# A change to a kernel

A Trainium2 kernel in Tile. Each change is traced through the code before it is run; then its result is given, and at the end why.

## The inputs

From the reference program:

~~~python
D_MODEL = 1024
BATCH = 1
SEQ = 1024
DEPTH = 1
CTX_LEN = 256
GRID_W = 64
D_F = D_MODEL // 2
N_FG = 4
FG = D_F // N_FG
D_M = D_MODEL // 2
N_H = 4
DH = D_M // N_H
CHUNK = 64
CONV_K = 3
N_GATE_KINDS = 4
FORGET_BIAS_LO = 3.0
FORGET_BIAS_HI = 6.0
N_BRANCH = 2
N_EXPERTS = 16
CAP_FACTOR = 2
D_FF_E = D_MODEL
EPS = 1e-6
OFF_F = 0
OFF_QK = OFF_F + D_F
OFF_V = OFF_QK + 2 * D_M
OFF_O = OFF_V + D_M
OFF_G = OFF_O + D_M
OFF_BR = OFF_G + N_GATE_KINDS * N_H
IN_COLS = OFF_BR + N_BRANCH * D_MODEL
kernel_name = 'hybrid_fourier_mlstm_ec_block'
_drawn_inputs = setup_inputs
def setup_inputs(seed: int = 0) -> dict:
    key = jax.random.key(seed)
    ks = jax.random.split(key, 20)
    nrm = jax.random.normal
    forget = jnp.linspace(FORGET_BIAS_LO, FORGET_BIAS_HI, N_H)
    zeros_h = jnp.zeros((N_H,))
    gate_base = jnp.stack([zeros_h, forget, zeros_h, forget])
    return {
        'x': nrm(ks[0], (BATCH, SEQ, D_MODEL), jnp.float32),
        'c': nrm(ks[1], (BATCH, D_MODEL), jnp.float32),
        'ctx': nrm(ks[2], (BATCH, CTX_LEN, D_MODEL), jnp.float32),
        'c_ctx': nrm(ks[3], (D_MODEL,), jnp.float32),
        'w_ada': nrm(ks[4], (DEPTH, D_MODEL, 6 * D_MODEL), jnp.float32) * (0.5 * D_MODEL ** -0.5),
        'b_ada': nrm(ks[5], (DEPTH, 6 * D_MODEL), jnp.float32) * 0.02,
        'g_norm1': 1.0 + 0.02 * nrm(ks[6], (DEPTH, D_MODEL), jnp.float32),
        'w_in': nrm(ks[7], (DEPTH, D_MODEL, IN_COLS), jnp.float32) * D_MODEL ** -0.5,
        'b_gates': gate_base[None] + 0.1 * nrm(ks[8], (DEPTH, N_GATE_KINDS, N_H), jnp.float32),
        'w_conv': nrm(ks[9], (DEPTH, CONV_K, CONV_K, 2 * D_M), jnp.float32) * (1.0 / CONV_K),
        'w_fourier': nrm(ks[10], (DEPTH, D_F, D_MODEL), jnp.float32) * D_F ** -0.5,
        'w_mlstm': nrm(ks[11], (DEPTH, D_M, D_MODEL), jnp.float32) * D_M ** -0.5,
        'w_out': nrm(ks[12], (DEPTH, D_MODEL, D_MODEL), jnp.float32) * D_MODEL ** -0.5,
        'g_norm2': 1.0 + 0.02 * nrm(ks[13], (DEPTH, D_MODEL), jnp.float32),
        'w_router': nrm(ks[14], (DEPTH, D_MODEL, N_EXPERTS), jnp.float32) * D_MODEL ** -0.5,
        'w_gate_e': nrm(ks[15], (DEPTH, N_EXPERTS, D_MODEL, D_FF_E), jnp.float32) * D_MODEL ** -0.5,
        'w_up_e': nrm(ks[16], (DEPTH, N_EXPERTS, D_MODEL, D_FF_E), jnp.float32) * D_MODEL ** -0.5,
        'w_down_e': nrm(ks[17], (DEPTH, N_EXPERTS, D_FF_E, D_MODEL), jnp.float32) * D_FF_E ** -0.5,
        'g_final': 1.0 + 0.02 * nrm(ks[18], (D_MODEL,), jnp.float32),
    }
def setup_inputs(seed=0):
    import zlib
    import numpy as np
    out = dict(_drawn_inputs(seed))
    spreads = {}
    factors = {'ctx': 7.632,
     'c_ctx': 6.975,
     'b_ada': 3.786,
     'g_norm1': 8.0,
     'g_norm2': 8.0,
     'g_final': 2.906}
    for name, (base, spread) in spreads.items():
        noise = np.random.default_rng([zlib.crc32(name.encode()), seed]).standard_normal(out[name].shape)
        drawn = base * np.exp(spread * noise) if base else spread * noise
        out[name] = __import__('jax').numpy.asarray(drawn.astype(out[name].dtype))
    for name, factor in factors.items():
        out[name] = (out[name] * factor).astype(out[name].dtype)
    return out
~~~

## The kernel

This version passes the check below. Parts that the changes do not touch are left out, as marked.

~~~python
import math
from contextlib import ExitStack
from functools import partial
import numpy as np
import concourse.bass as bass
import concourse.tile as tile
from concourse import mybir
from concourse._compat import with_exitstack
F32 = mybir.dt.float32
F32R = mybir.dt.float32r
BF16 = mybir.dt.bfloat16
I32 = mybir.dt.int32
AF = mybir.ActivationFunctionType
ALU = mybir.AluOpType
AX = mybir.AxisListType
PSUM = bass.MemoryType.PSUM
DRAM = bass.MemoryType.DRAM
D = 1024
T = 1024
TC = 256
NH = 4
DH = 128
NE = 16
CAP = 128
EPS = 1e-6
NEG = -1e30
KSCALE = float(np.float32(DH ** -0.5))
C_ID, C_SEL2, C_ONE, C_COS, C_SIN, C_MF, C_MB, C_TRI, C_IOTA, C_TOK, C_S16 = (
    0, 128, 130, 258, 386, 514, 642, 770, 898, 1026, 1042)
C_N = 1058
C_EARLY = 258
OFFP = 128.0
@with_exitstack
def hybrid_block(ctx: ExitStack, tc: tile.TileContext, I, out, taps=None):
# ... lines 35 to 37 left out
    class Engine:
        def __init__(self, eng):
            self.eng, self.last = eng, None
        def __getattr__(self, name):
            def call(*a, **k):
                r = getattr(self.eng, name)(*a, **k)
                if self in keep:
                    if self.last is not None:
                        after(r, self.last)
                    self.last = r
                return r
            return call
    def keep_order(*engines):
        keep[:] = engines
        for e in engines:
            e.last = None
    def after(a, b):
        tc.add_manual_dep(a.ins, b.ins.name,
                          mybir.DependencyInfo(mybir.DependencyClass.NoSync, mybir.DependencyReason.DATA),
                          reason="order")
    V, A, PE = Engine(nc.vector), Engine(nc.scalar), Engine(nc.tensor)
    SP, G = Engine(nc.sync), nc.gpsimd
    def tap(name, ap, idx=None):
        if name in taps:
            t = taps[name]
            SP.dma_start(t if idx is None else t[idx], ap)
    pool = lambda name, bufs, **kw: ctx.enter_context(tc.tile_pool(name=name, bufs=bufs, **kw))
    cp = pool("cp", 1)
# ... lines 66 to 71 left out
    def nm(s):
        n_uid[0] += 1
        return f"{s}_{n_uid[0]}"
    SLOTS = dict(X=(16, 4096), s4=(12, 4224), row=(6, 5120), pad=(2, 4752), wr=(2, 4224), wq=(2, 4224), wh=(3, 4096), wl=(2, 4096), wx=(1, 4096))
    def slot(tag):
        def get(shape, dt=F32, n=tag):
            return sp.tile(shape, dt, name=nm(n), tag=tag, bufs=SLOTS[tag][0])
        return get
    xs_, s4, row, padt, wr_, wq_, wh_, wl_, wx_ = (
        slot(t) for t in ("X", "s4", "row", "pad", "wr", "wq", "wh", "wl", "wx"))
    whi = lambda shape, dt=F32R: wh_(shape, dt)
    n_lo, n_wr = [0], [0]
    def wr(shape, dt=F32, n="wr"):
        n_wr[0] += 1
        return (wr_, wq_)[n_wr[0] % 2](shape, dt, n)
    def wlo(shape, dt=F32R):
        n_lo[0] += 1
        return (wl_, wl_, wx_)[n_lo[0] % 3](shape, dt)
    def mm(n="mm"):
        return pm.tile([128, 512], F32, name=nm(n), tag="mm", bufs=4)
    def ml(n="ml"):
        return pl.tile([128, 512], F32, name=nm(n), tag="ml", bufs=4)
    def small(shape, n, dt=F32, bufs=2):
        return sm.tile(shape, dt, name=nm(n), tag=n, bufs=bufs)
    def stg(shape, dt=F32):
        return sm.tile(shape, dt, name=nm("stg"), tag="stg", bufs=2)
    def split(hi, lo, src):
        a = A.copy(hi, src)
        return a, V.tensor_sub(lo, src, hi.bitcast(F32))
    def mm3(o, ah, al, bh, bl, start, stop):
        PE.matmul(o, ah, bh, start=start, stop=False)
        PE.matmul(o, ah, bl, start=False, stop=False)
        PE.matmul(o, al, bh, start=False, stop=stop)
    side = []
    def spawn(g, wait=0):
        side.append([g, wait])
    def tick(n=1):
        for _ in range(n):
            for e in list(side):
                if e[1] > 0:
                    e[1] -= 1
                elif next(e[0], "end") == "end":
                    side.remove(e)
    def drain(*names):
        while side:
            tick()
    cst = cp.tile([128, C_N], F32, name="cst")
    ccr = cp.tile([128, 8, 2], F32, name="ccr")
    SP.dma_start(ccr, I["cc"])
    vec = cp.tile([128, 16 + 8 + 72], F32, name="vec")
# ... lines 122 to 131 left out
    trib, oneb = cp.tile([128, 128], BF16, name="trib"), cp.tile([128, 128], BF16, name="oneb")
    G.memset(oneb, 1.0)
    eps = cp.tile([128, 1], F32, name="eps")
    V.memset(eps, EPS)
    cs = cp.tile([128, 8, 32], F32, name="cs")
    V.memset(cs, 0.0)
    A.activation(cs[:, :, 0:2], ccr, AF.Silu)
    def rms_cols(acc, rs):
        m = acc.shape[-1] // 128
        p = ml("ssq")
        for i in range(m):
            PE.matmul(p[:, i:i + 1], acc[:, 128 * i:128 * i + 128], ones[:, 0:1], start=True, stop=True)
        A.activation(rs[:, 0:m], p[:, 0:m], AF.Sqrt, bias=eps, scale=1.0 / D)
        V.reciprocal(rs[:, 0:m], rs[:, 0:m])
    def rms_rows(rs, m):
        p = ml("rb")
        for i in range(m):
            PE.matmul(p[:, 128 * i:128 * i + 128], rs[:, i:i + 1].to_broadcast([128, 128]), ident,
                      start=True, stop=True)
        return p[:, 0:128 * m]
    def keep_warm(n):
        p = ml("fill")
        for _ in range(n):
            PE.matmul(p, oneb, oneb[:, None, :].to_broadcast([128, 4, 128]), start=True, stop=True)
    shc = cp.tile([128, 8, 2, 2], F32, name="shc")
    gsc = cp.tile([128, 8, 2], F32, name="gsc")
    Hh, Hl = [], []
    WARM = [36, 6, 6, 6, 4]
    k0w = []
    def wk0(i):
        r = wr([128, 2, 384])
        SP.dma_start(r, I["wk0"][i])
        k0w.append(r)
    adaw = {}
    def ada1_load(dc):
        adaw[dc] = []
        for kh in range(2):
            r = xs_([128, 4, 256], n="ada")
            SP.dma_start(r, I["ada1"][dc, kh])
            adaw[dc] += [r[:, i, :] for i in range(4)]
    def ada1(dc, ks=range(8)):
        if 0 in ks:
            adap[dc] = ml("ada")
        for k in ks:
            j = k % 4
            PE.matmul(adap[dc][32 * j:32 * j + 32, 0:256], cs[:, k, :], adaw[dc][k], start=(k < 4), stop=(k >= 4),
                      tile_position=(0, 32 * j))
    def ada1_copy(dc):
        adar[dc] = stg([128, 256])
        A.copy(adar[dc], adap[dc][:, 0:256])
    def ada1_cols(dc):
        p, R = adap.pop(dc), adar.pop(dc)
        for kd in range(2):
            PE.matmul(p[:, 256 + 2 * kd:258 + 2 * kd], R[:, 128 * kd:128 * kd + 128], sel2, start=True, stop=True)
        b = bada.rearrange("p (a b) -> p a b", b=8)[:, :, dc:dc + 1]
        V.tensor_add(shc[:, dc], p[:, 256:260].rearrange("p (a b) -> p a b", b=2), b.to_broadcast([128, 2, 2]))
        V.tensor_scalar(gsc[:, dc, :], shc[:, dc, 1, :], 1.0, gn1[:, dc:dc + 1], op0=ALU.add, op1=ALU.mult)
    def h_mul(dc, s=slice(0, T), r=None):
        V.tensor_mul(xt[dc][:, s], xt[dc][:, s], rb[:, s] if r is None else r)
    def h_prep(dc, s=slice(0, T)):
        if dc == len(Hh):
            Hh.append(xs_([128, T], F32R, "Hh"))
            Hl.append(xs_([128, T], F32R, "Hl"))
        A.activation(xt[dc][:, s], xt[dc][:, s], AF.Identity, bias=shc[:, dc, 0, 0:1], scale=gsc[:, dc, 0:1])
        split(Hh[dc][:, s], Hl[dc][:, s], xt[dc][:, s])
        tap("hx", xt[dc][:, s], (dc, slice(0, 128), s))
    def k0_split(i):
        k0h[i], k0l[i] = whi([128, 2, 384]), wlo([128, 2, 384])
        split(k0h[i], k0l[i], k0w[i])
    def k0_part(dc, hs=(0, 1), pss=range(3)):
        uh, ul = k0h[dc // 2], k0l[dc // 2]
        kk = dc % 2
        for ps in pss:
            for (g, h), o in zip(g1, acc_k):
                if h in hs:
                    PE.matmul(o, (uh, ul, uh)[ps][:, kk, 128 * g:128 * g + 128],
                              (Hh, Hh, Hl)[ps][dc][:, 512 * h:512 * h + 512],
                              start=(dc == 0 and ps == 0), stop=(dc == 7 and ps == 2))
    g1 = [(g, h) for g in range(3) for h in range(2)]
    half = [slice(0, 512), slice(512, 1024)]
    adap, adar, k0h, k0l = {}, {}, {}, {}
    rs = [small([128, 4], "rs") for _ in range(2)]
    SP.dma_start(cst[:, 0:C_EARLY], I["cst"][:, 0:C_EARLY])
    xt = [s4([128, T], n="xt") for _ in range(8)]
    rb = row([128, T], n="rb")
    acc = row([128, T], n="acc")
    def x_load(h):
        for k in range(8):
            SP.dma_start(xt[k][:, half[h]], I["xT"][k][:, half[h]])
    x_load(0)
    ada1_load(0)
    wk0(0)
    ada1_load(1)
    x_load(1)
    ada1_load(2)
    wk0(1)
    ada1_load(3)
    keep_order(V, A, PE)
    sq = [{}, {}]
    def square(h, k):
        sq[h][k] = acc[:, half[h]] if k == 0 else (whi, stg)[k % 2]([128, 512], F32)
        A.activation(sq[h][k], xt[k][:, half[h]], AF.Square)
    def add(h, k):
        V.tensor_add(acc[:, half[h]], acc[:, half[h]], sq[h][k])
    square(0, 0)
    for k in range(1, 8):
        square(0, k)
        add(0, k)
    A.activation(rs[0][:, 0:1], eps, AF.Sqrt)
    keep_warm(WARM[0])
    ada1(0, range(4))
    rms_cols(acc[:, half[0]], rs[0])
    ada1(0, range(4, 8))
    ada1_load(4)
    ada1_copy(0)
    r = rms_rows(rs[0], 4)
    h_mul(0, half[0], r)
    ada1_cols(0)
    h_mul(1, half[0], r)
    h_mul(2, half[0], r)
    k0_split(0)
    for k in range(8):
        sq[1][k] = acc[:, half[1]] if k == 0 else (row if k < 5 else stg if k == 7 else whi)([128, 512], F32)
    sx = [xt[k][:, half[1]] for k in range(8)]
    def square(k):
        A.activation(sq[1][k], sx[k], AF.Square)
    def plus(e, a, b):
        e.tensor_add(sq[1][a], sq[1][a], sq[1][b])
    for k in range(3):
        G.tensor_mul(sq[1][k], sx[k], sx[k])
        if k:
            plus(G, 0, k)
    keep_warm(WARM[1])
    h_prep(0, half[0])
    A.copy(rb[:, half[0]], r)
    acc_k = [mm("k0") for _ in range(4)] + [ml("k0") for _ in range(2)]
    ada1(1, range(4))
    k0_part(0, (0,))
    ada1(1, range(4, 8))
    ada1_load(5)
    square(3)
    square(4)
    ada1_copy(1)
    keep_warm(WARM[2])
    V.tensor_mul(sq[1][5], sx[5], sx[5])
    ada1_cols(1)
    plus(V, 3, 4)
    plus(V, 3, 5)
    h_prep(1, half[0])
    square(6)
    square(7)
    plus(V, 0, 3)
    plus(V, 6, 7)
    plus(V, 0, 6)
    keep_warm(WARM[3])
    k0_part(1, (0,))
    ada1(2)
    ada1_load(6)
    k0h[1], k0l[1] = whi([128, 2, 384]), wlo([128, 2, 384])
    split(k0h[1], k0l[1], k0w[1])
    ada1_copy(2)
    rms_cols(acc[:, half[1]], rs[1])
    ada1_cols(2)
    r = rms_rows(rs[1], 4)
    h_mul(0, half[1], r)
    h_prep(2, half[0])
    h_mul(1, half[1], r)
    h_prep(0, half[1])
    keep_warm(WARM[4])
    k0_part(2, (0,))
    h_mul(2, half[1], r)
    h_prep(1, half[1])
    ada1(3)
    ada1_load(7)
    ada1_copy(3)
    k0_part(0, (1,))
    ada1_cols(3)
    h_prep(2, half[1])
    A.copy(rb[:, half[1]], r)
    k0_part(1, (1,))
    h_mul(3)
    ada1(4)
    ada1_copy(4)
    h_prep(3)
    k0_part(2, (1,))
    ada1_cols(4)
    h_mul(4)
    wk0(2)
    cxt = []
    Ch = [s4([128, 4, TC], F32R, "Ch") for _ in range(2)]
    Cl = [s4([128, 4, TC], F32R, "Cl") for _ in range(2)]
    accc = row([128, TC], n="accc")
    def ctx_load():
        for i in range(2):
            t = row([128, 4, TC], n="cxt")
            SP.dma_start(t, I["ctxT"][i])
            cxt.extend([t[:, j, :] for j in range(4)])
    def ctx_squares(ks):
        for k in ks:
            q = accc if k == 0 else padt([128, TC], n="sq")
            A.activation(q, cxt[k], AF.Square)
            if k:
                V.tensor_add(accc, accc, q)
    def ctx_h(k):
        V.tensor_mul(cxt[k], cxt[k], rbc)
        A.activation(cxt[k], cxt[k], AF.Identity, bias=shc[:, k, 0, 1:2], scale=gsc[:, k, 1:2])
        split(Ch[k // 4][:, k % 4, :], Cl[k // 4][:, k % 4, :], cxt[k])
    W = {}
    def fetch(name, src, shape):
        r = wr(shape)
        SP.dma_start(r, src)
        wh, wl = whi(shape), wlo(shape)
        split(wh, wl, r)
        W[name] = (wh, wl)
    for dc in range(3, 8):
        if dc == 3:
            ctx_load()
        if dc == 4:
            wk0(3)
        if dc == 5:
            SP.dma_start(cst[:, C_EARLY:C_N], I["cst"][:, C_EARLY:C_N])
        if dc + 2 < 8:
            ada1(dc + 2)
            ada1_copy(dc + 2)
        if dc + 2 < 8:
            h_mul(dc + 2)
        k0_part(dc, pss=range(1))
        if dc + 2 < 8:
            ada1_cols(dc + 2)
        if dc + 1 < 8:
            h_prep(dc + 1)
        if dc in (3, 5):
            k0_split(dc // 2 + 1)
        if 3 <= dc <= 6:
            ctx_squares(range(2 * dc - 6, 2 * dc - 4))
        k0_part(dc, pss=range(1, 3))
        if dc == 6:
            rms_cols(accc, rs[0])
            fetch(("w", 7), I["wt"][7], [128, 8, 128])
    rbc = row([128, TC], n="rbc")
    A.copy(rbc, rms_rows(rs[0], 2))
    keep_order()
    qkD = dr.tile([128, 8, 8, 128], F32, name="qkD")
    ktD = dr.tile([128, 10, 4, 128], F32, name="ktD")
    vD = [dr.tile([128, 516], F32, name=f"vD{t}") for t in range(10)]
    def k_tok(src, nt, t0, h):
        st = s4([128, nt, 128], n="ktok")
        for b in range(0, nt, 4):
            m = min(4, nt - b)
            p = ml("ktr")
            for j in range(m):
                PE.transpose(p[:, 128 * j:128 * j + 128], src[:, 128 * (b + j):128 * (b + j) + 128], ident)
            A.copy(st[:, b:b + m, :], p[:, :128 * m].rearrange("p (a b) -> p a b", b=128))
            yield
        SP.dma_start(ktD[:, t0:t0 + nt, h, :], st)
    def conv_x(ti, pad):
        ca = s4([128, 16, 64], n="ca")
        caf = ca.rearrange("p r c -> p (r c)")
        for j in range(9):
            src = pad[:, j // 3:j // 3 + 16, j % 3:j % 3 + 64]
            w = wcv[:, 9 * ti + j:9 * ti + j + 1]
            if j == 0:
                V.tensor_scalar(ca, src, w, None, op0=ALU.mult)
            else:
                V.scalar_tensor_tensor(ca, src, w, ca, op0=ALU.mult, op1=ALU.add)
            if j in (2, 5):
                yield
        A.activation(caf, caf, AF.Silu)
        SP.dma_start(qkD[:, :, ti, :], caf.rearrange("p (t j) -> p t j", j=128))
        tap("qk", caf, ti)
        if ti >= 4:
            spawn(k_tok(caf, 8, 2, ti - 4), 2)
        yield
    def conv_c(h, pad):
        ti = 4 + h
        ca = s4([128, 256], n="ca")
        V.tensor_scalar(ca, pad[:, 0:256], wcv[:, 9 * ti + 3:9 * ti + 4], None, op0=ALU.mult)
        for j in (1, 2):
            V.scalar_tensor_tensor(ca, pad[:, j:j + 256], wcv[:, 9 * ti + 3 + j:9 * ti + 4 + j], ca,
                                   op0=ALU.mult, op1=ALU.add)
        A.activation(ca, ca, AF.Silu)
        spawn(k_tok(ca, 2, 0, h), 2)
        yield
    convs = []
    def conv_run():
        while True:
            if convs:
                c = convs.pop(0)
                if c is None:
                    return
                yield from c
            else:
                yield
    def pad_x(get=padt):
        pad = get([128, 18, 66], n="pad")
        G.memset(pad, 0.0)
        return pad
    def pad_fill(pad, h, o):
        A.copy(pad[:, 1 + 8 * h:9 + 8 * h, 1:65], o.rearrange("p (r c) -> p r c", c=64))
    for g in range(3):
        pad = pad_x() if g < 2 else None
        if g < 2:
            for h in range(2):
                pad_fill(pad, h, acc_k[2 * g + h])
            convs.append(conv_x(4 + g, pad))
    spawn(conv_run())
    G.tensor_copy(trib, triS)
    def px_half(name, h, o):
        wh, wl = W[name]
        s = slice(512 * h, 512 * h + 512)
        for k in range(8):
            mm3(o, wh[:, k, :], wl[:, k, :], Hh[k][:, s], Hl[k][:, s], k == 0, k == 7)
    pad2 = pad_x(row)
    for h in range(2):
        pad_fill(pad2, h, acc_k[4 + h])
    convs.append(conv_x(6, pad2))
    padc = []
    def ctx_k(name, h):
        wh, wl = W[name]
        o = mm("pc")
        for k in range(8):
            mm3(o[:, :256], wh[:, k, :], wl[:, k, :], Ch[k // 4][:, k % 4, :], Cl[k // 4][:, k % 4, :],
                k == 0, k == 7)
        if h == 0:
            padc.append(row([128, 4, 258], n="padc"))
            G.memset(padc[0][:, :, 0:258:257], 0.0)
        A.copy(padc[0][:, h, 1:257], o[:, :256])
        convs.append(conv_c(h, padc[0][:, h, :]))
    def qk_tile(name, ti):
        pad = pad_x(row if ti == 7 else padt)
        for h in range(2):
            o = mm("px")
            px_half(name, h, o)
            pad_fill(pad, h, o)
            if h == 1:
                convs.append(conv_x(ti, pad))
            tick()
    vgh, vgl = {}, {}
    def vg_fetch(hf):
        for i in range(2):
            r = wr([128, 4, 264])
            SP.dma_start(r, I["wvg"][hf, i])
            get = (s4, row)[hf]
            vgh[hf, i], vgl[hf, i] = get([128, 4, 264], F32R, "vgh"), get([128, 4, 264], F32R, "vgl")
            c, d = split(vgh[hf, i].rearrange("p a b -> p (a b)"), vgl[hf, i].rearrange("p a b -> p (a b)"),
                         r.rearrange("p a b -> p (a b)"))
            if hf == 0:
                after(c, A.last)
                after(d, V.last)
# ... lines 481 to 495 left out
    def vg_tile(hf, t):
        o = mm("vg")
        for k in range(8):
            if t < 2:
                a, b = (z[k // 4][:, k % 4, 128 * t:128 * t + 128] for z in (Ch, Cl))
            else:
                a, b = (z[k][:, 128 * (t - 2):128 * (t - 2) + 128] for z in (Hh, Hl))
            mm3(o[:, :264], a, b, vgh[hf, k // 4][:, k % 4, :], vgl[hf, k // 4][:, k % 4, :], k == 0, k == 7)
        if len(vts) % 4 == 0:
# ... lines 505 to 507 left out
        vts.append(vt)
        A.copy(vt[:, :, 0:128], o[:, 0:256].rearrange("p (a b) -> p a b", b=128))
        A.copy(Gt[:, t, 8 * hf:8 * hf + 8], o[:, 256:264])
        SP.dma_start(vD[t][:, 258 * hf:258 * hf + 258], vt.rearrange("p a b -> p (a b)"))
    vs = []
# ... lines 513 to 520 left out
    for h in range(4):
        if h < 3:
            ctx_k(("c", h), h)
        else:
            ctx_k(("w", 7), 3)
        if h == 0:
# ... lines 527 to 545 left out
    rD = dr.tile([8, 8, 128], F32, name="rD")
    dD = dr.tile([8, 8, 128], F32, name="dD")
    def row_store(dst, d, src):
        SP.dma_start(dst[:, 4 * d:4 * d + 4, :].rearrange("t r j -> r t j"),
                     src[:, 256:1280].rearrange("r (t j) -> r t j", j=128))
    dnD = dr.tile([2, 4, 10], F32, name="dnD")
    def rows():
        V.tensor_add(Gt, Gt, bg[:, None, :].to_broadcast([128, 10, 16]))
        for d in range(2):
            A.activation(ls[:, :, d, :], g5[:, :, d, 1, :], AF.Abs)
        A.activation(ls, ls, AF.Exp, scale=-1.0)
        A.activation(ls, ls, AF.Ln, bias=1.0)
        G.memset(zc, 1.0)
        G.memset(zc[0:32, 0:1], 0.0)
        G.memset(zc[32:64, 127:128], 0.0)
        yield
        IR, FR = row([64, 1280], n="IR"), row([64, 1280], n="FR")
        for t0 in (0, 4, 8):
# ... lines 564 to 572 left out
            for j in range(m):
                PE.transpose(p[:, 128 * j:128 * j + 128], gp[:, j].rearrange("p a b c -> p (a b c)"), ident)
            A.copy(IR[:, 128 * t0:128 * (t0 + m)], p[0:64, :128 * m])
            A.copy(FR[:, 128 * t0:128 * (t0 + m)], p[64:128, :128 * m])
        yield
        cum, mr = row([64, 1280], n="cum"), row([64, 1280], n="mr")
        V.tensor_tensor_scan(mr[0:32, :], FR[0:32, :], IR[0:32, :], 0.0, op0=ALU.add, op1=ALU.max)
        V.tensor_tensor_scan(mr[32:64, 255::-1], FR[32:64, 255::-1], IR[32:64, 255::-1], 0.0,
                             op0=ALU.add, op1=ALU.max)
        V.tensor_tensor_scan(mr[32:64, 1279:255:-1], FR[32:64, 1279:255:-1], IR[32:64, 1279:255:-1],
                             mr[32:64, 0:1], op0=ALU.add, op1=ALU.max)
        yield
        for t in range(10):
            s = slice(128 * t, 128 * t + 128)
            V.tensor_tensor_scan(cum[0:32, s], zc[0:32, :], FR[0:32, s], 0.0, op0=ALU.mult, op1=ALU.add)
            sr = slice(128 * t + 127, 128 * t - 1 if t else None, -1)
            V.tensor_tensor_scan(cum[32:64, sr], zc[32:64, ::-1], FR[32:64, sr], 0.0, op0=ALU.mult, op1=ALU.add)
            if t == 4:
                yield
# ... lines 592 to 605 left out
        for d in range(2):
            row_store(rD, d, IR[32 * d:32 * d + 4])
        A.activation(RT2[0:64, :], mr, AF.Exp, scale=-1.0)
        V.tensor_add(dn, RE, M0)
        A.activation(dn, dn, AF.Exp)
# ... lines 611 to 623 left out
        for t in range(10):
            p = ml("ctr")
            for i, rt in enumerate((RT1, RT2)):
                PE.transpose(p[:, 128 * i:128 * i + 128], rt[:, 128 * t:128 * t + 128], ident)
            A.copy(col[:, t].rearrange("p a b c -> p (a b) c"),
                   p[:, 0:256].rearrange("p (a b) -> p a b", b=32)[:, :, 0:4])
            if t == 4:
                yield
    cD = [[dr.tile([128, 516], F32, name=f"cD{d}_{t}") for t in range(8)] for d in range(2)]
    order = (list(range(10)), [1, 0, 9, 8, 7, 6, 5, 4, 3, 2])
    def states():
        ld = {}
        def load(s):
            for d in range(2):
                t = order[d][s]
                kt = s4([128, 4, 128], n="kt")
                SP.dma_start(kt, ktD[:, t])
                vt = s4([128, 4, 129], n="vl")
                SP.dma_start(vt.rearrange("p a b -> p (a b)"), vD[t])
                ld[s, d] = (kt, vt)
# ... lines 644 to 646 left out
        for s in range(9):
            if s < 8:
                load(s + 1)
            for d in range(2):
# ... lines 651 to 654 left out
                for h in range(4):
                    G.tensor_scalar(kt[:, h, :], kt[:, h, :], wa[:, h:h + 1], KSCALE, op0=ALU.mult, op1=ALU.mult)
                for b in range(2):
                    p = ml("cu")
# ... lines 659 to 661 left out
                    if s == 0:
                        V.tensor_copy(cn[:, 2 * b:2 * b + 2, :], p[:, :258].rearrange("p (a b) -> p a b", b=129))
                    else:
                        for j in range(2):
                            h = 2 * b + j
                            V.scalar_tensor_tensor(cn[:, h, :], prev[d][:, h, :], dnb[:, d, h, t:t + 1],
                                                   p[:, 129 * j:129 * j + 129], op0=ALU.mult, op1=ALU.add)
                prev[d] = cn
                if s >= 1:
                    SP.dma_start(cD[d][order[d][s + 1] - 2], cn.rearrange("p a b -> p (a b)"))
            yield
    soD = dr.tile([128, 4, T], F32, name="soD")
    hmD = [dr.tile([128, 4, 512], F32, name=f"hmD{hf}") for hf in range(2)]
    mask = cst[:, C_MF:C_MF + 256].rearrange("p (d j) -> p d j", d=2)
    def chunk(t):
        tt = t + 2
        ts_ = slice(128 * t, 128 * t + 128)
        qk = s4([128, 8, 128], n="qk")
        SP.dma_start(qk, qkD[:, t])
# ... lines 681 to 694 left out
        for d in range(2):
            V.tensor_add(rbt[:, d], rbt[:, d], mask[:, d:d + 1, :].to_broadcast([128, 4, 128]))
            for h in range(4):
                A.activation(rbt[:, d, h, :], rbt[:, d, h, :], AF.Exp, bias=colA(tt, d)[:, h:h + 1])
            G.tensor_mul(qd[:, d], qd[:, d], qk[:, 0:4, :])
        yield
        for d in range(2):
            V.scalar_tensor_tensor(rbt[:, d], kq3, KSCALE, rbt[:, d], op0=ALU.mult, op1=ALU.mult)
        hs = row([128, 4, 128], n="hs")
        so = row([128, 4, 128], n="so")
        SP.dma_start(so, soD[:, :, ts_])
        yield
        for d in range(2):
# ... lines 708 to 717 left out
            for h in range(4):
                src = po[h // 2][:, 129 * (h % 2):129 * (h % 2) + 128]
                if d == 0:
                    A.activation(hs[:, h, :], src, AF.Copy, scale=ri[:, h:h + 1])
                else:
                    V.scalar_tensor_tensor(hs[:, h, :], src, ri[:, h:h + 1], hs[:, h, :], op0=ALU.mult, op1=ALU.add)
            yield
        tap("hm", hs.rearrange("p a b -> p (a b)"), t)
        p = ml("htr")
        for h in range(4):
# ... lines 728 to 730 left out
    def outputs():
        live = []
        for t in range(8):
            live.append(chunk(t))
            for _ in range(2):
                live = [g for g in live if next(g, "end") != "end"]
                yield
        while live:
            live = [g for g in live if next(g, "end") != "end"]
            yield
    def mlstm_fourier():
        yield from rows()
        yield
        yield from states()
        yield from outputs()
        yield from fourier()
    fuD = dr.tile([128, 4, 512], F32, name="fuD")
    uT = {}
    Fh0, Fl0 = [], []
    def fourier():
        tabh, tabl = [], []
        for ci in range(2):
            r = wr([128, 4, 258])
            SP.dma_start(r, I["tab"][ci])
            th, tl = row([128, 4, 258], F32R, "th"), row([128, 4, 258], F32R, "tl")
            split(th.rearrange("p a b -> p (a b)"), tl.rearrange("p a b -> p (a b)"),
                  r.rearrange("p a b -> p (a b)"))
            tabh.append(th)
            tabl.append(tl)
        yield
        for g in range(4):
# ... lines 762 to 772 left out
            spec = small([128, 2], "spec")
            A.copy(spec[:, 0:1], ps[:, 0:1])
            A.mul(spec[:, 1:2], ps[:, 0:1], -1.0)
            eh, el = s4([128, 2, 4, 128], F32R, "eh"), s4([128, 2, 4, 128], F32R, "el")
            for eo in range(2):
                pe_ = ml("eo")
                for q in range(4):
                    PE.matmul(pe_[:, 128 * q:128 * q + 128], ue[:, eo, q // 2, 128 * (q % 2):128 * (q % 2) + 128],
                              (cosC, sinC)[eo], start=True, stop=True)
                split(eh[:, eo].rearrange("p a b -> p (a b)"), el[:, eo].rearrange("p a b -> p (a b)"), pe_)
            yield
            pq = []
# ... lines 785 to 792 left out
            pe_, qe_ = stg([128, 258]), stg([128, 258])
            A.activation(pe_[:, 0:258:2], pq[0][:, 0:258:2], AF.Identity, bias=spec[:, 0:1])
            A.activation(pe_[:, 1:258:2], pq[0][:, 1:258:2], AF.Identity, bias=spec[:, 1:2])
            A.copy(qe_, pq[2][:, 0:258])
            ab = s4([128, 4, 258], n="ab")
            V.tensor_add(ab[:, 0], pe_, pq[1][:, 0:258])
# ... lines 799 to 807 left out
            SP.dma_start(fuD[:, g, :], fu[:, 512:1024])
            tap("fu", fu, g)
            if g % 2 == 0:
                Fh0.append(s4([128, 2, 512], F32R, "Fh"))
                Fl0.append(s4([128, 2, 512], F32R, "Fl"))
            split(Fh0[-1][:, g % 2, :], Fl0[-1][:, g % 2, :], fu[:, 0:512])
            yield
    arD = dr.tile([4, D], F32, name="arD")
    def ada_rows():
        for rd in range(2):
# ... lines 818 to 825 left out
            for k in range(8):
                for i in range(2):
                    r = wr([128, 2, 512])
                    SP.dma_start(r, I["ada2"][rd, k, i])
                    if k == 0:
                        V.tensor_scalar(sums[i], r, cs[:, k, 0:1], None, op0=ALU.mult)
                    else:
                        V.scalar_tensor_tensor(sums[i], r, cs[:, k, 0:1], sums[i], op0=ALU.mult, op1=ALU.add)
                yield
            p = ml("ada")
# ... lines 836 to 840 left out
            if rd == 1:
                V.scalar_tensor_tensor(ar[0:64, :], ar[0:64, :], 1.0, gn2, op0=ALU.add, op1=ALU.mult)
            SP.dma_start(arD[2 * rd:2 * rd + 2].rearrange("a (h c) -> (a h) c", c=512), ar[0:128:32, :])
    def bc(i, get=s4):
        t = get([128, D], n="bc")
        SP.dma_start(t, arD[i].partition_broadcast(128))
        return t
    sgD = [[dr.tile([128, 2, 512], F32, name=f"sgD{d}_{h}") for h in range(2)] for d in range(8)]
    def o_tile(name, i):
        so = s4([128, T], n="so")
        for h in range(2):
            o = mm("px")
            px_half(name, h, o)
            A.activation(so[:, 512 * h:512 * h + 512], o, AF.Sigmoid)
            tick()
        SP.dma_start(soD[:, i, :], so)
    def br_tile(name, i):
        for h in range(2):
            o = mm("px")
            px_half(name, h, o)
            sg = stg([128, 512])
            A.activation(sg, o, AF.Sigmoid)
            SP.dma_start(sgD[i % 8][h][:, i // 8, :], sg)
            tick()
    def u_tile(name, g):
        uT[g] = s4([128, T], n="uT")
        for h in range(2):
            o = mm("px")
            px_half(name, h, o)
            A.copy(uT[g][:, 512 * h:512 * h + 512], o)
            tick()
# ... lines 872 to 886 left out
    def m_half(hf, Mh, Ml):
        for i in range(2):
            r = wr([128, 2, 512])
            SP.dma_start(r, hmD[hf][:, 2 * i:2 * i + 2, :])
            Mh.append(s4([128, 2, 512], F32R, "Mh"))
            Ml.append(s4([128, 2, 512], F32R, "Ml"))
            last_m = split(Mh[-1], Ml[-1], r)[0]
        return last_m
    def f_half(hf, Fh, Fl):
        for i in range(2):
            r = wr([128, 2, 512])
            SP.dma_start(r, fuD[:, 2 * i:2 * i + 2, :])
            Fh.append(s4([128, 2, 512], F32R, "Fh"))
            Fl.append(s4([128, 2, 512], F32R, "Fl"))
            split(Fh[-1], Fl[-1], r)
# ... lines 902 to 906 left out
        def load(k):
            if k < 8:
                r[k] = s4([128, D])
                SP.dma_start(r[k], I["wo"][k])
# ... lines 911 to 925 left out
    wrt = cp.tile([128, 8, 32], F32, name="wrt")
    G.memset(wrt, 0.0)
    SP.dma_start(wrt[:, :, 0:NE], I["wrt"])
    accD = dr.tile([T, D], F32, name="accD")
    hxD = dr.tile([T, D], F32, name="hxD")
    aff = cp.tile([128, 8, NE], F32, name="aff")
# ... lines 932 to 934 left out
    c16 = cp.tile([128, NE], F32, name="c16")
# ... lines 936 to 941 left out
    V.tensor_mul(wrt, wrt, g2c[:, :, None].to_broadcast([128, 8, 32]))
    def x1_turn(x1, hT, b, copy=None):
        p = ml("x1t")
        for j in range(4):
            PE.transpose(p[:, 128 * j:128 * j + 128], x1[:, 128 * (4 * b + j):128 * (4 * b + j) + 128], ident)
        (copy or A.copy)(hT[:, 4 * b:4 * b + 4, :], p.rearrange("p (a b) -> p a b", b=128))
    def router(ps, hT, ks):
        for k in ks:
            j = k % 4
            PE.matmul(ps[32 * j:32 * j + 32, 0:128], wrt[:, k, :], hT[:, k, :], start=(k < 4), stop=(k >= 4),
                      tile_position=(0, 32 * j))
    def softmax(t, ps, rstd, mid=lambda: None, copy=None):
        lc = small([128, 128], "lc", bufs=1)
        (copy or A.copy)(lc, ps[:, 0:128])
# ... lines 956 to 959 left out
        A.activation(lt, lt, AF.Exp, bias=mx[:, 0:1], accum_out=mx[:, 1:2])
# ... lines 961 to 966 left out
        hx = wlo([128, D], F32)
# ... lines 968 to 974 left out
        def store():
            SP.dma_start(hxD[128 * t:128 * t + 128, :], hx)
            SP.dma_start(accD[128 * t:128 * t + 128, :], x1)
            tap("x1", x1, t)
# ... lines 979 to 984 left out
        A.activation(xr, x1, AF.Square, accum_out=st[:, 0:1])
# ... lines 986 to 997 left out
    def half_sort(t0, reg):
        S, wk = srt[0:64, 384 * reg:384 * reg + 64], srt[0:64, 384 * reg + 64:384 * reg + 128]
        M = [srt[0:32, 384 * reg + 128 + 128 * i:384 * reg + 256 + 128 * i] for i in range(2)]
# ... lines 1001 to 1023 left out
    def bitonic(M, a, d):
        while d:
            i4, o4 = (m.rearrange("p (b c d) -> p b c d", c=2, d=d) for m in (M[a], M[1 - a]))
            V.tensor_max(o4[:, :, 0, :], i4[:, :, 0, :], i4[:, :, 1, :])
            V.tensor_tensor(o4[:, :, 1, :], i4[:, :, 0, :], i4[:, :, 1, :], op=ALU.min)
            a = 1 - a
            d //= 2
            yield 3
        return a
# ... lines 1033 to 1049 left out
    def steps(g, n):
        k = 0
        for _ in g:
            k += 1
            if k % n == 0:
                yield
    def pair_sort(t0):
        yield from steps(half_sort(t0, 0), 8)
        yield
        if t0:
            yield from steps(take_in(t0, 0), 8)
        yield
        yield from steps(take_in(t0, 1, first=(t0 == 0)), 8)
    def y_fetch(d):
        fetch(("y", d), I["wfm"][d], [128, 8, 128])
    def wo_half(t4, nh, at):
        o = mm("wo")
        s = slice(t4 % 2 * 128, t4 % 2 * 128 + 128)
        for k in range(8):
            h, l = mg[k // 4, t4 // 2]
            mm3(o, h[:, k % 4, s], l[:, k % 4, s], wo[k, nh][:, 0, :], wo[k, nh][:, 1, :], k == 0, k == 7)
            at(k)
        return o
    RUN = [0, 0, 0, 0, 0, 6, 5, 5]
    KEEP = (V, A, PE)
    LOADS = [8, 0, 0, 4, 0, 0, 8, 5, 4]
# ... lines 1076 to 1134 left out
    AHEAD = 3
# ... lines 1136 to 1148 left out
    def load():
# ... lines 1150 to 1157 left out
        if gathered:
            tc.add_manual_dep(dma.ins, gathered.pop().ins.name,
# ... lines 1160 to 1162 left out
    def loads(n):
        for _ in range(n):
            load()
    def prepare(shared=False):
# ... lines 1167 to 1170 left out
        if shared:
            last["V"] = V.tensor_sub(wl[:, 0:512], raw[:, 0:512], wh[:, 0:512].bitcast(F32))
            g = G.tensor_sub(wl[:, 512:1024], raw[:, 512:1024], wh[:, 512:1024].bitcast(F32))
            tc.add_manual_dep(g.ins, last["V"].ins.name,
# ... lines 1175 to 1177 left out
            last["V"] = V.tensor_sub(wl, raw, wh.bitcast(F32))
# ... lines 1179 to 1204 left out
    def early(t):
        x1, st = x1s[t], sts[t]
        hTs[t] = wr_([128, 8, 128])
        if t < 7:
            A.activation(st[:, 2:3], eps, AF.Sqrt)
        x1_turn(x1, hTs[t], 0)
        A.activation(xrs[t][:, 0:512], x1[:, 0:512], AF.Square, accum_out=st[:, 0:1])
        V.tensor_scalar(st[:, 1:2], st[:, 0:1], 1.0 / D, EPS, op0=ALU.mult, op1=ALU.add)
    def late(t, copy=None):
        x1, st = x1s[t], sts[t]
        A.activation(xrs[t][:, 512:1024], x1[:, 512:1024], AF.Square, accum_out=st[:, 2:3])
        A.activation(st[:, 2:3], st[:, 2:3], AF.Sqrt, bias=st[:, 1:2], scale=1.0 / D)
        x1_turn(x1, hTs[t], 1, copy)
        V.reciprocal(st[:, 3:4], st[:, 2:3])
        A.activation(st[:, 2:3], eps, AF.Exp)
    def listed(t0, reg):
        yield from half_sort(t0, reg)
        yield from take_in(t0, 0)
        yield from take_in(t0, 1)
    def x1_half(t, nh, o):
        n = slice(512 * nh, 512 * nh + 512)
        V.tensor_mul(x1s[t][:, n], o, ga1b[:, n])
        V.tensor_add(x1s[t][:, n], x1s[t][:, n], xrs[t][:, n])
    def do_router(t):
        pss[t] = ml("lg")
        router(pss[t], hTs[t], range(8))
    def do_list(t0):
        bg.append(listed(t0, 1))
# ... lines 1233 to 1239 left out
    def x_fetch(t):
        xrs[t] = wq_([128, D])
        SP.dma_start(xrs[t], I["xr"][t])
# ... lines 1243 to 1247 left out
        def at(k):
            run(RUN[i])
            if k in hooks[i]:
                hooks[i][k]()
# ... lines 1252 to 1283 left out
    for _ in take_in(6, 0):
        pass
    for _ in take_in(6, 1, last=True):
        pass
    m1 = srt[0:16, 128:129]
    V.tensor_reduce(m1, top[top_at[0]], axis=AX.X, op=ALU.min)
# ... lines 1290 to 1305 left out
    pos = cp.tile([128, NE, 8], BF16, name="pos")
    pe2 = srt[:, 384:640].rearrange("p (a t e) -> p a t e", a=2, t=8)
    def ranks(s):
        V.scalar_tensor_tensor(pe2[:, :, :, s], pr4[:, :, :, s], -OFFP, ge[:, :, :, s], op0=ALU.add, op1=ALU.mult)
        V.tensor_add(pos[:, s, :].rearrange("p e t -> p t e"), pe2[:, 0, :, s], pe2[:, 1, :, s])
# ... lines 1311 to 1321 left out
    def one_hot(e):
        oneh[e] = stg([128, 128, 8], BF16)
        V.tensor_tensor(oneh[e].rearrange("p j (a b) -> p j a b", b=2),
                        iot2[:, :, None, :].to_broadcast([128, 128, 4, 2]),
                        pos[:, e:e + 1, :].rearrange("p o (a b) -> p o a b", b=2).to_broadcast([128, 128, 4, 2]),
                        op=ALU.is_equal)
    def choose(e):
        p = ml("sel")
        for t in range(8):
            PE.matmul(p[:, 0:5], oneh[e][:, :, t], ta[:, t, e, :], start=(t == 0), stop=(t == 7))
        ix[e] = small([128, 1], "ix", I32, bufs=4)
        vl[e] = small([128, 1], "vl", F32, bufs=4)
        V.tensor_scalar(ix[e], p[:, 0:1], p[:, 1:2], None, op0=ALU.add)
        V.tensor_reduce(vl[e], p[:, 2:5], axis=AX.X, op=ALU.add)
        xsr[e] = wr_([128, D], n="xsr")
        return G.indirect_dma_start(out=xsr[e], out_offset=None, in_=hxD,
                                    in_offset=bass.IndirectOffsetOnAxis(ap=ix[e][:, :1], axis=0))
    def turn(e):
        xs[e] = transp(xsr[e], row)
    def transp(src, get):
        r = []
        for b in range(2):
            p = ml("tr")
            for j in range(4):
                PE.transpose(p[:, 128 * j:128 * j + 128], src[:, 128 * (4 * b + j):128 * (4 * b + j) + 128], ident)
            r.append(get([128, 2, 4, 128], F32R, "tr"))
            split(r[b][:, 0], r[b][:, 1], p.rearrange("p (a b) -> p a b", b=128))
        return r
# ... lines 1350 to 1366 left out
    SHARED = ((0, 3), (2, 7), (1, 4), (1, 7))
    sg_, hid = {}, {}
    def gate(e, hooks):
        o = product(e, 0, xs[e], hooks)
        sg_[e] = s4([128, D], n="sg")
        for n in range(2):
            after(A.activation(sg_[e][:, 512 * n:512 * n + 512], o[n], AF.Silu), last["A"])
    def up(e, hooks):
        o = product(e, 1, xs[e], hooks)
        for n in range(2):
            s = slice(512 * n, 512 * n + 512)
            after(V.tensor_mul(sg_[e][:, s], sg_[e][:, s], o[n]), last["V"])
    def hidden(e):
        hid[e] = transp(sg_[e], padt)
# ... lines 1381 to 1391 left out
        G.indirect_dma_start(out=accD, out_offset=bass.IndirectOffsetOnAxis(ap=ix[e][:, :1], axis=0),
                             in_=y, in_offset=None, compute_op=ALU.add)
# ... lines 1394 to 1397 left out
    for _ in range(4):
# ... lines 1399 to 1402 left out
    def row_fetch(src):
        r = stg([128, 512])
        for h in range(2):
            SP.dma_start(r[32 * h:32 * h + 1, :], src[512 * h:512 * h + 512].unsqueeze(0))
        return r
    def row_spread(r):
        b = s4([128, D], n="bc")
        for h in range(2):
            q = slice(32 * h, 32 * h + 1)
            p = ml("bc")
            PE.matmul(p, ones[q, :], r[q, :], start=True, stop=True, tile_position=(32 * h, 0))
            A.copy(b[:, 512 * h:512 * h + 512], p)
        return b
# ... lines 1416 to 1446 left out
    G.indirect_dma_start(out=ar, out_offset=None, in_=accD,
                         in_offset=bass.IndirectOffsetOnAxis(ap=ix[e][:, :1], axis=0))
    def norm(o, a):
        st = small([128, 4], "sf", bufs=9)
        A.activation(o, a, AF.Square, accum_out=st[:, 0:1])
        A.activation(st[:, 1:2], st[:, 0:1], AF.Sqrt, bias=eps, scale=1.0 / D)
        V.reciprocal(st[:, 2:3], st[:, 1:2])
        return V.scalar_tensor_tensor(o, a, st[:, 2:3], gfb, op0=ALU.mult, op1=ALU.mult)
    stores = []
    def finish(t0, t1):
        for t in range(t0, t1):
            o = row([128, D], n="fo")
            last["fo"] = norm(o, fin[t])
            stores.append(SP.dma_start(out[128 * t:128 * t + 128, :], o))
# ... lines 1461 to 1467 left out
    for d in stores:
        tc.add_manual_dep(last_rows.ins, d.ins.name,
# ... lines 1470 to 1534 left out
def kernel(**inputs):
    import concourse.bacc as _bacc
    from concourse.bass_utils import run_bass_kernel_spmd as _run
    arrays = {f"in_{k}_dram": v for k, v in _layout(inputs).items()}
    nc = _bacc.Bacc("TRN2", target_bir_lowering=False, num_devices=1)
    I = {k[3:-5]: nc.dram_tensor(k, v.shape, mybir.dt.from_np(v.dtype), kind="ExternalInput").ap()
         for k, v in arrays.items()}
    out = nc.dram_tensor("out_0_dram", (T, D), F32, kind="ExternalOutput").ap()
    with tile.TileContext(nc) as tc:
        hybrid_block(tc, I, out)
    r = _run(nc, [arrays], core_ids=[0])
    return r.results[0]["out_0_dram"].reshape(1, T, D)
~~~

## The check

Each version is built for the chip and then run in the instruction-level simulator with its race detector on. The run must end, and the outputs must be finite and agree with the reference within bounds. A version can fail by a data race, a semaphore race, a deadlock, NaN or inf, wrong values, a read of memory that it has not written, or a refusal by the build. The simulator fills memory that was never written with NaN and refuses most reads of bytes that still belong to an earlier tile. Tile gives a tile its slot at its first write; tiles of one tag take their slots in the order in which the code first writes them, while other ready work may be reordered; a deadlock over slots is found when the kernel is built.

## Change 1, to the kernel above

~~~diff
--- before.py
+++ after.py
@@ -187,14 +187,16 @@
         V.tensor_add(shc[:, dc], p[:, 256:260].rearrange("p (a b) -> p a b", b=2), b.to_broadcast([128, 2, 2]))
         V.tensor_scalar(gsc[:, dc, :], shc[:, dc, 1, :], 1.0, gn1[:, dc:dc + 1], op0=ALU.add, op1=ALU.mult)
     def h_mul(dc, s=slice(0, T), r=None):
-        V.tensor_mul(xt[dc][:, s], xt[dc][:, s], rb[:, s] if r is None else r)
+        V.scalar_tensor_tensor(xt[dc][:, s], xt[dc][:, s], gsc[:, dc, 0:1], rb[:, s] if r is None else r,
+                               op0=ALU.mult, op1=ALU.mult)
     def h_prep(dc, s=slice(0, T)):
         if dc == len(Hh):
             Hh.append(xs_([128, T], F32R, "Hh"))
             Hl.append(xs_([128, T], F32R, "Hl"))
-        A.activation(xt[dc][:, s], xt[dc][:, s], AF.Identity, bias=shc[:, dc, 0, 0:1], scale=gsc[:, dc, 0:1])
-        split(Hh[dc][:, s], Hl[dc][:, s], xt[dc][:, s])
-        tap("hx", xt[dc][:, s], (dc, slice(0, 128), s))
+        sh = shc[:, dc, 0, 0:1]
+        A.activation(Hh[dc][:, s], xt[dc][:, s], AF.Identity, bias=sh)
+        V.scalar_tensor_tensor(Hl[dc][:, s], xt[dc][:, s], sh, Hh[dc][:, s].bitcast(F32),
+                               op0=ALU.add, op1=ALU.subtract)
     def k0_split(i):
         k0h[i], k0l[i] = whi([128, 2, 384]), wlo([128, 2, 384])
         split(k0h[i], k0l[i], k0w[i])
@@ -222,9 +224,9 @@
     ada1_load(0)
     wk0(0)
     ada1_load(1)
-    x_load(1)
     ada1_load(2)
     wk0(1)
+    x_load(1)
     ada1_load(3)
     keep_order(V, A, PE)
     sq = [{}, {}]
@@ -245,67 +247,59 @@
     ada1_load(4)
     ada1_copy(0)
     r = rms_rows(rs[0], 4)
+    ada1_cols(0)
     h_mul(0, half[0], r)
-    ada1_cols(0)
-    h_mul(1, half[0], r)
-    h_mul(2, half[0], r)
     k0_split(0)
+    A.copy(rb[:, half[0]], r)
+    keep_warm(WARM[1])
+    ada1(1)
+    ada1_copy(1)
+    h_prep(0, half[0])
+    acc_k = [mm("k0") for _ in range(4)] + [ml("k0") for _ in range(2)]
+    ada1_cols(1)
+    h_mul(1, half[0])
+    k0_part(0, (0,))
+    ada1(2)
+    ada1_load(5)
+    h_prep(1, half[0])
+    ada1_copy(2)
+    k0h[1], k0l[1] = whi([128, 2, 384]), wlo([128, 2, 384])
+    split(k0h[1], k0l[1], k0w[1])
+    ada1_cols(2)
+    h_mul(2, half[0])
+    k0_part(1, (0,))
+    h_prep(2, half[0])
     for k in range(8):
         sq[1][k] = acc[:, half[1]] if k == 0 else (row if k < 5 else stg if k == 7 else whi)([128, 512], F32)
     sx = [xt[k][:, half[1]] for k in range(8)]
     def square(k):
         A.activation(sq[1][k], sx[k], AF.Square)
-    def plus(e, a, b):
-        e.tensor_add(sq[1][a], sq[1][a], sq[1][b])
-    for k in range(3):
-        G.tensor_mul(sq[1][k], sx[k], sx[k])
-        if k:
-            plus(G, 0, k)
-    keep_warm(WARM[1])
-    h_prep(0, half[0])
-    A.copy(rb[:, half[0]], r)
-    acc_k = [mm("k0") for _ in range(4)] + [ml("k0") for _ in range(2)]
-    ada1(1, range(4))
-    k0_part(0, (0,))
-    ada1(1, range(4, 8))
-    ada1_load(5)
-    square(3)
-    square(4)
-    ada1_copy(1)
-    keep_warm(WARM[2])
-    V.tensor_mul(sq[1][5], sx[5], sx[5])
-    ada1_cols(1)
-    plus(V, 3, 4)
-    plus(V, 3, 5)
-    h_prep(1, half[0])
-    square(6)
-    square(7)
-    plus(V, 0, 3)
-    plus(V, 6, 7)
-    plus(V, 0, 6)
+    def plus(a, b):
+        V.tensor_add(sq[1][a], sq[1][a], sq[1][b])
+    square(0)
+    square(1)
+    plus(0, 1)
+    for k in range(2, 8):
+        if k == 5:
+            V.tensor_mul(sq[1][5], sx[5], sx[5])
+        else:
+            square(k)
+        plus(0, k)
+    k0_part(2, (0,))
+    ada1(3)
+    ada1_load(6)
+    ada1_copy(3)
+    rms_cols(acc[:, half[1]], rs[1])
+    ada1_cols(3)
     keep_warm(WARM[3])
-    k0_part(1, (0,))
-    ada1(2)
-    ada1_load(6)
-    k0h[1], k0l[1] = whi([128, 2, 384]), wlo([128, 2, 384])
-    split(k0h[1], k0l[1], k0w[1])
-    ada1_copy(2)
-    rms_cols(acc[:, half[1]], rs[1])
-    ada1_cols(2)
     r = rms_rows(rs[1], 4)
     h_mul(0, half[1], r)
-    h_prep(2, half[0])
+    h_prep(0, half[1])
     h_mul(1, half[1], r)
-    h_prep(0, half[1])
-    keep_warm(WARM[4])
-    k0_part(2, (0,))
     h_mul(2, half[1], r)
     h_prep(1, half[1])
-    ada1(3)
     ada1_load(7)
-    ada1_copy(3)
     k0_part(0, (1,))
-    ada1_cols(3)
     h_prep(2, half[1])
     A.copy(rb[:, half[1]], r)
     k0_part(1, (1,))
@@ -353,13 +347,13 @@
         if dc + 2 < 8:
             ada1(dc + 2)
             ada1_copy(dc + 2)
-        if dc + 2 < 8:
-            h_mul(dc + 2)
         k0_part(dc, pss=range(1))
         if dc + 2 < 8:
             ada1_cols(dc + 2)
         if dc + 1 < 8:
             h_prep(dc + 1)
+        if dc + 2 < 8:
+            h_mul(dc + 2)
         if dc in (3, 5):
             k0_split(dc // 2 + 1)
         if 3 <= dc <= 6:
~~~

### Trace

1. Hunks in order.
   - `h_mul` becomes `V.scalar_tensor_tensor`: xt times `gsc[:, dc, 0:1]` times rb or r.
   - `h_prep` writes Hh straight from the activation with bias `sh`, writes Hl on V as (xt + sh) − Hh, and loses its tap.
   - `x_load(1)` moves behind `ada1_load(2)` and `wk0(1)` on SP.
   - The prologue is reordered: tags ml, stg, wh, row, X. GpSimd's squares become A squares, and `WARM[2]` and `WARM[4]` go unused.
   - In the loop, `h_mul(dc + 2)` moves behind `ada1_cols` and `h_prep(dc + 1)`.

2. Algebra. Before: xt = x·rb, then xt·gsc + shc, then the split. After: xt = (x·gsc)·rb, and Hh = Identity(xt + sh) rounded to F32R. Then Hl = (xt + sh) − Hh, from `op0=ALU.add, op1=ALU.subtract`. The operand order (out, in0, scalar, in1) is the one `conv_x` uses. The split still adds up to the same h, up to fp32 rounding. `ctx_h` multiplies `cxt[k]` by `rbc` alone and keeps its own `scale=gsc[:, k, 1:2]`, so the context path is not scaled twice.

3. Operand legality. In `h_mul`, xt is in SBUF, gsc is a [128,1] fp32 pointer scalar in SBUF, and r is the one tensor input in PSUM. The Trainium skill's PSUM page forbids a second PSUM tensor input, and there is none. In `h_prep` all three inputs are in SBUF, start at partition 0 and are fp32 views. The output is F32R, as `split` had it.

4. `h_mul` now needs gsc. Is each `gsc[:, dc]` written first?
   - dc 0: `ada1_cols(0)` stands directly before `h_mul(0, half[0], r)`.
   - dc 1: `ada1_cols(1)`, then `h_mul(1, half[0])`.
   - dc 2: `ada1_cols(2)`, then `h_mul(2, half[0])`.
   - dc 3: `ada1_cols(3)` stands before `rms_rows(rs[1], 4)`, well ahead of `h_mul(3)`.
   - dc 4: `ada1_cols(4)`, then `h_mul(4)`.
   - dc 5 to 7: in trips 3, 4 and 5, `ada1_cols(dc + 2)` precedes the moved `h_mul(dc + 2)`.
   
   Back-to-back V writes and reads of gsc would be stale on the chip without a wait, as the Trainium skill's VectorE page says. Both are tile accesses through access patterns, so Tile records the dependency and places the wait.

5. Does `h_prep` ever precede its `h_mul`? Trip 3 does `h_prep(4)`, with `h_mul(4)` before the loop. Trip 4 does `h_prep(5)`, with `h_mul(5)` in trip 3. Trip 6 does `h_prep(7)`, with `h_mul(7)` in trip 5. For half 1, h_mul 0 precedes prep 0, h_mul 1 and 2 precede prep 1, and prep 2 follows.

6. Reads of rb. `A.copy(rb[:, half[0]], r)` precedes `h_mul(1, half[0])`, which has r=None. `A.copy(rb[:, half[1]], r)` precedes the full-width `h_mul(3)`. The name `r` is rebound only after half 0 has used it.

7. Do the squares of half 1 see unscaled x? Up to the end of the squares, the h_mul calls touch only `half[0]`. `h_mul(0, half[1], r)` comes after `rms_cols`. The sum is k=0 into `acc[:, half[1]]`, then `plus(0, 1)` and k=2..7: all eight once. k=5 is written by V.tensor_mul and read by plus.

8. PSUM tag ml, 4 slots, in first-write order: fill, ada0, ssq, r, fill, ada1, acc_k[4], ada2, ada3, ssq, fill, r', acc_k[5], ada4.
   - At r: ada0 and r are live, with ssq going away.
   - At ada1: r is released by `A.copy(rb...)`, which waits on nothing later.
   - At the second ssq: acc_k[4], ada3 and ssq, so 3; ada2 was read by `ada1_cols(2)`.
   - At acc_k[5]: acc_k[4], r' and itself, so 3. ada4 comes after the copy of r'.
   
   The peak stays within 4. mm holds only the four acc_k tiles.

9. Tag wh, 3 slots. After the first squares: k0h[0], then k0h[1], then sq5, then sq6. k0h[0] lives to `k0_part(1, (1,))` and k0h[1] to `k0_part(3)`, so sq5 has the third slot and sq6 must wait for it. Can that wait close a cycle? `square(6)` on A waits for V's `plus(0, 5)`. That waits on the V product and the earlier A squares 0 to 4, all before `square(6)` on A. No cycle. k0h[2] in trip 3 takes a slot that sq6 or k0h[0] has left. The wlo counter still goes 1, 2, 3, 4.

10. Tag stg, 2 slots: adar0, adar1, adar2, sq7, adar3. adar2 may take adar0's place; sq7 takes adar1's, dead after `ada1_cols(1)`; adar3 takes adar2's, dead after `ada1_cols(2)`. Each release is earlier on every engine. Row: rb, acc and sq1 to sq4 make exactly 6, as before; the ctx tiles follow, after the pluses.

11. Tag X, 16 slots. Loads 0 to 4 take 10, H0 makes 12, load 5 makes 14, H1 makes 16. H2 makes 18 against the 6 tiles freed by ada1(0), (1) and (2). Load 6: 20 against 8 freed by ada1(3). Load 7: 22 against 8. H3: 24 against 10. Trips 3 to 5 add 2 and free 2 each: H6 brings 30 against 16. H7: 32 against 16, exactly 16 live. Each releasing `ada1` stands earlier in PE order and needs none of the later tiles.

12. PE, A and V cross-order. PE's `ada1_cols(1)` waits on A's `ada1_copy(1)`, which waits on PE's `ada1(1)` before it. `k0_part(0, (0,))` needs `h_prep(0, half[0])` and `k0_split(0)`, both earlier. `k0_part(2, (0,))` stands after the squares but needs only `h_prep(2, half[0])` and k0h[1], both earlier. The later squares do not wait on it. In the loop, `h_mul(dc+2)` on V is needed only by a later trip's prep.

13. PSUM sharing. r is read by V in `h_mul` and by A in the copy. The same-bank pair lies within one tile, and Tile serialises it. ada matmuls run in banks other than acc_k's, so `start=True` in `ada1_cols` clears no bits of an open sum. Within the ada bank the accumulation is complete and copied before columns 256 to 259 are written.

14. Does anything else read xt after prep, expecting the shifted value? The removed tap did; `x_fetch` loads the residual from `I["xr"]` into new tiles. No printed line reads xt later. The old three-argument `plus` has no printed caller left.

15. DMA order: `x_load(1)` is only later on SP, and the squares of half 1 wait on it through Tile. xt slots were taken by `x_load(0)`. No space grows.

16. Weighing. The riskiest new access is `h_mul` reading gsc, closed by `ada1_cols(dc)` standing before every such call. Next is sq6 in the full wh tag, closed by `plus(0, 5)` preceding `square(6)`. Remaining doubt is a rounding-level shift that changes an expert choice near the cut. The forecast is a pass.

Verdict before the run: it passes the check (chance of passing: 90 in 100).

### Result

The version passed the check. It also gave the right result on a Trainium2 chip.

## Why change 1 passed

A near version read memory that it had not written, or went out of bounds:

~~~text
RuntimeError: Attempt to read data for sbuf tensor gsc_86 (id: 14) accessed memory that's uninitialized
~~~

From that version to this one:

~~~diff
--- before.py
+++ after.py
@@ -348,6 +348,4 @@
             ada1(dc + 2)
             ada1_copy(dc + 2)
-        if dc + 2 < 8:
-            h_mul(dc + 2)
         k0_part(dc, pss=range(1))
         if dc + 2 < 8:
@@ -355,4 +353,6 @@
         if dc + 1 < 8:
             h_prep(dc + 1)
+        if dc + 2 < 8:
+            h_mul(dc + 2)
         if dc in (3, 5):
             k0_split(dc // 2 + 1)
~~~

The change moves the scale `gsc[:, dc, 0:1]` out of `h_prep` and into `h_mul`. `h_mul` therefore now depends on `ada1_cols(dc)`, whose last line writes `gsc[:, dc, :]`. The place where this breaks most easily is the loop.

Before the loop, `ada1_cols` has run for 0 to 4. Trip 3 then calls `h_mul(5)`, and the only writer of column 5 is `ada1_cols(5)` in that same trip. In this version `ada1_cols(dc + 2)` comes first and `h_mul(dc + 2)` follows `h_prep(dc + 1)`.

The near version kept `h_mul(dc + 2)` right after `ada1_copy(dc + 2)`, ahead of `ada1_cols(dc + 2)`. Nothing had yet written that column, and the simulator stopped with uninitialized memory in `gsc_86`. The message names the tile, not the column or the trip. Column 5 in trip 3 is the likely one, since every earlier `h_mul` has its `ada1_cols` before it.

The rule comes from the code and the message: Tile can order a read only behind a write that the code issues before it. In the kernel before the change the early position was harmless, because `h_mul` read only xt and `rb`.

The late position still serves its reader, since `h_prep(5)` comes in trip 4.

The trace in hindsight. The forecast was right. Step 4 decided it: it lists the writer of gsc before each `h_mul`, including trips 3, 4 and 5, and step 16 names that same read as the riskiest, which the near version's message bears out. Step 5 closes the other side, `h_mul` before its `h_prep`. The counts for ml, wh, stg, row and X in steps 8 to 11 recount correctly. The result settles the doubt in step 16: the reordered rounding did not push the output past the check. Step 14's claim on xt covers printed lines only.

To carry over. When a scale moves from a later helper into an earlier one, list for every call, loop trips included, the line that writes that scale's column, and check that it comes first in the code.
